# A change to a kernel

A Trainium2 kernel in raw Bass. Each change is traced through the code before it is run; then its result is given, and at the end why.

## The inputs

From the reference program:

~~~python
D_MODEL = 1024
BATCH = 1
SEQ = 512
DEPTH = 1
CONV_CH = D_MODEL
CONV_WIDTH = 31
N_HEADS = 16
HEAD_DIM = 64
ATTN_DIM = N_HEADS * HEAD_DIM
DILATION_GROUPS = ((128, 1), (512, 4), (2048, 16))
ATTN_BLOCK = 128
D_FF = 2816
FFN_CONV_WIDTH = 3
EPS = 1e-6
SPLITS = (2 * CONV_CH, 2 * CONV_CH + ATTN_DIM, 2 * CONV_CH + 2 * ATTN_DIM, 2 * CONV_CH + 3 * ATTN_DIM)
IN_COLS = 2 * CONV_CH + 3 * ATTN_DIM + 2 * D_MODEL
DEPTH_2 = 2
CHUNK = 64
Q_BLOCK = 128
N_MIXERS = 3
HEAD_DIM_2 = D_MODEL // N_HEADS
INNER = N_HEADS * HEAD_DIM_2
IDX_HEADS = 8
IDX_DIM = 64
TOPK_MAX = 256
DIFF_HEADS = N_HEADS // 2
DIFF_DIM = HEAD_DIM_2
ROPE_THETA = 10000.0
LN_EPS = 1e-5
RMS_EPS = 1e-5
ALPHA = (2.0 * DEPTH_2) ** 0.25
BETA = (8.0 * DEPTH_2) ** -0.25
A_IN = 4 * INNER + IDX_HEADS * IDX_DIM + IDX_HEADS + IDX_DIM
B_IN = 4 * INNER
C_IN = 4 * INNER
_drawn_inputs = setup_inputs
def setup_inputs(seed=0):
    out = dict(first_inputs(seed))
    for name, value in second_inputs(seed + 1).items():
        if name != "x":
            out[name + "_2"] = value
    return out
def setup_inputs(seed=0):
    import zlib
    import numpy as np
    out = dict(_drawn_inputs(seed))
    spreads = {}
    factors = {'gate_b': 8.0, 'conv_b': 3.847, 'q_norm_g': 3.914, 'k_norm_g': 3.407, 'ffn_conv_b': 3.867}
    for name, (base, spread) in spreads.items():
        noise = np.random.default_rng([zlib.crc32(name.encode()), seed]).standard_normal(out[name].shape)
        drawn = base * np.exp(spread * noise) if base else spread * noise
        out[name] = __import__('jax').numpy.asarray(drawn.astype(out[name].dtype))
    for name, factor in factors.items():
        out[name] = (out[name] * factor).astype(out[name].dtype)
    return out
~~~

## The kernel

This version passes the check below. Parts that the changes do not touch are left out, as marked.

~~~python
from contextlib import ExitStack
import concourse.bass as bass
import numpy as np
from concourse import mybir
F32 = mybir.dt.float32
F32R = mybir.dt.float32r
ALU = mybir.AluOpType
ACT = mybir.ActivationFunctionType
AX = mybir.AxisListType
P = 128
SEQ = 512
TT = SEQ // P
D = 1024
KT = D // P
HEADS = 16
HD = 64
# ... lines 17 to 19 left out
FT = FF // P
FCW = 3
IH = 8
# ... lines 23 to 25 left out
LN_EPS = 1e-5
ALPHA = 4.0 ** 0.25
SLAB = KT * P
SLOTS = 4
BIG = 1e30
MARK = -3e38
CREDIT = 8
# ... lines 33 to 40 left out
SLAB0, _n = {}, 0
for _name, _count in PHASES:
    SLAB0[_name] = _n
# ... lines 44 to 51 left out
TILE0, _n = {}, 8
for _name, _count in TILES:
    TILE0[_name] = _n
    _n += _count
PHASE_SLABS = dict(PHASES)
X0, X_TURNS, X_FREE = {}, {}, {}
# ... lines 58 to 60 left out
    X0[_name], X_TURNS[_name] = _hi, _turn
    X_FREE[_name] = SLAB_END[_after] if _after else 0
# ... lines 63 to 99 left out
def program(nc, x, wstream, consts, small, lnv, out):
    with ExitStack() as ctx:
# ... lines 102 to 104 left out
        def sem(name):
            if name not in sems:
                sems[name] = ctx.enter_context(nc.semaphore(name))
            return sems[name]
        PSUM = ctx.enter_context(nc.psum_tensor("PSUM", [P, 8, SEQ], F32))
        W_HI = fixed("W_HI", [P, SLOTS, SLAB], F32R)
        W_LO = fixed("W_LO", [P, SLOTS, SLAB], F32R)
        X_HI = fixed("X_HI", [P, KT, SEQ], F32R)
        X_LO = fixed("X_LO", [P, KT, SEQ], F32R)
        GATE_A = fixed("GATE_A", [P, KT, SEQ])
        GATE_B = fixed("GATE_B", [P, KT, SEQ])
# ... lines 116 to 121 left out
        row_ms = fixed("row_sums", [P, 2 * TT])
        qscale = fixed("qscale", [P, 1])
        X_SCALED = GATE_B[:, :, :].rearrange("p k s -> p (k s)").rearrange("p (t d) -> p t d", t=TT)
        RESIDUAL = GATE_B[:, :, :].rearrange("p k s -> p (k s)").rearrange("p (t d) -> p t d", t=TT)
        X_TOKENS = GATE_A[:, :, :].rearrange("p k s -> p (k s)").rearrange("p (t d) -> p t d", t=TT)
# ... lines 127 to 129 left out
        with nc.sbuf_tensor("O_HI", [P, TT, D], F32R) as O_HI:
            with nc.sbuf_tensor("O_LO", [P, TT, D], F32R) as O_LO:
# ... lines 132 to 137 left out
        with nc.sbuf_tensor("CONV_IN", [P, KT, SEQ + CW - 1], F32) as CONV_IN:
            pass
        CONV_LO = conv.enter_context(nc.sbuf_tensor("CONV_LO", [P, KT, SEQ], F32R))
        conv.enter_context(nc.sbuf_tensor("pad", [P, KT, CW - 1], F32))
# ... lines 142 to 146 left out
        CONV_SQ = CONV_IN[:, :, 0:SEQ]
        conv.close()
        att = scope.enter_context(ExitStack())
        def attention_buffer(name, shape, dt=F32):
            return att.enter_context(nc.sbuf_tensor(name, shape, dt))
        QK_HI = attention_buffer("QK_HI", [P, 2, 2, SEQ], F32R)
        QK_LO = attention_buffer("QK_LO", [P, 2, 2, SEQ], F32R)
        V_HI = attention_buffer("V_HI", [P, TT, 2, P], F32R)
        V_LO = attention_buffer("V_LO", [P, TT, 2, P], F32R)
        PROBS = attention_buffer("PROBS", [P, 2, 10 * P])
        PT_HI = attention_buffer("PT_HI", [P, 2, PT_BLOCKS, P], F32R)
        PT_LO = attention_buffer("PT_LO", [P, 2, PT_BLOCKS, P], F32R)
        soft_stats = attention_buffer("soft_stats", [P, 3, TT, 2])
        INVERSE = attention_buffer("INVERSE", [P, SEQ])
# ... lines 161 to 163 left out
        def index_buffer(name, shape, dt=F32):
            return ix.enter_context(nc.sbuf_tensor(name, shape, dt))
        INDEX_Q = index_buffer("INDEX_Q", [P, TT, SEQ])
        INDEX_KW = index_buffer("INDEX_KW", [P, TT, IH + HD])
        INDEX_KW_T = index_buffer("INDEX_KW_T", [P, SEQ])
        INDEX_K = index_buffer("INDEX_K", [P, TT, P])
# ... lines 170 to 178 left out
        def stick_buffer(name, shape, dt=F32):
            return stick.enter_context(nc.sbuf_tensor(name, shape, dt))
        STICK_QK_HI = stick_buffer("STICK_QK_HI", [P, 2, 2, SEQ], F32R)
        STICK_QK_LO = stick_buffer("STICK_QK_LO", [P, 2, 2, SEQ], F32R)
        STICK_V_HI = stick_buffer("STICK_V_HI", [P, TT, P], F32R)
        STICK_V_LO = stick_buffer("STICK_V_LO", [P, TT, P], F32R)
        STICK_LOGS = stick_buffer("STICK_LOGS", [P, 2, TRI_W + P])
        STICK_HI = stick_buffer("STICK_HI", [P, 2, TRI_W], F32R)
        STICK_LO = stick_buffer("STICK_LO", [P, 2, TRI_W], F32R)
        TRIANGLES = stick_buffer("TRIANGLES", [P, 4, P], F32R)
        NORM_GAINS = stick_buffer("NORM_GAINS", [P, 2, D])
        norm_stats = stick_buffer("norm_stats", [P, TT, 2, 6])
        mean_var = stick_buffer("mean_var", [P, TT, 2])
# ... lines 192 to 194 left out
        FFN_HI = ffn.enter_context(nc.sbuf_tensor("FFN_HI", [P, FT, SEQ], F32R))
        FFN_LO = ffn.enter_context(nc.sbuf_tensor("FFN_LO", [P, FT, SEQ], F32R))
# ... lines 197 to 212 left out
        def o_part(k):
            return slice(k * P, (k + 1) * P)
# ... lines 215 to 217 left out
        w_neg, slab_done = sem("w_neg"), sem("slab_done")
        tile_free = sem("tile_free")
# ... lines 220 to 223 left out
        ident = cst("ident")
# ... lines 225 to 236 left out
        def pair_turns(eng, pair):
            for i in range(PAIRS):
                pair(i, i % 2, first=i == 0, last=i == PAIRS - 1)
        block = ctx.enter_context(nc.Block())
        @block.sync
        def _(sp):
            for t in range(TT):
                sp.dma_start(X_TOKENS[:, t, :], x[t * P:(t + 1) * P, :]).then_inc(x_in[t], 16)
            sp.dma_start(CONST[:, :], consts).then_inc(const_in, 16)
            sp.dma_start(SMALLS[:, :], small).then_inc(const_in, 16)
# ... lines 247 to 255 stand in the diff
                r = n % SLOTS
                pool.wait_ge(w_hi_in[r], 16 * (n // SLOTS + 1))
                pool.tensor_scalar(W_LO[:, r, :], W_HI[:, r, :].bitcast(F32), -1.0, 0.0, ALU.mult, ALU.add)\
                    .then_inc(w_neg, 1)
                pool.wait_ge(w_neg, n + 1)
                pool.dma_start(W_LO[:, r, :], wstream[n], accum_op=ALU.add).then_inc(w_lo_in[r], 16)
            pool.memset(zero[:, :], 0.0).then_inc(sem("filled"), 1)
            for n in range(SLABS):
                if n >= SLOTS:
# ... lines 265 to 270 left out
        def _(pe):
            def slab_ready(n):
                pe.wait_ge(w_lo_in[n % SLOTS], 16 * (n // SLOTS + 1))
            def mm3(o, lh, ll, rh, rl, start, stop):
                pe.matmul(o, lh, rh, start=start, stop=False)
                pe.matmul(o, lh, rl, start=False, stop=False)
                return pe.matmul(o, ll, rh, start=False, stop=stop)
            def transpose_x(name, src, ready):
                for t in range(TT):
                    pe.wait_ge(*ready(t))
                    for k in range(KT):
                        mm = pe.transpose(PSUM[:, k, t * P:(t + 1) * P], src[:, t, k * P:(k + 1) * P], ident)
                        if t == TT - 1:
                            mm.then_inc(sem("x_turned"), 1)
            def x_ready(name, least=0):
                return lambda k: pe.wait_ge(sem("x_lo"), X0[name] + max(k, least) + 1)
            def f_phase(name, ready, hi=lambda k: X_HI[:, k, :], lo=lambda k: X_LO[:, k, :], upper=0):
                s0, t0 = SLAB0[name], TILE0[name]
                def turn(i, first):
                    for j in range(4):
                        s = (s0 + 4 * i + j) % SLOTS
                        slab_ready(s0 + 4 * i + j)
                        pe.wait_ge(tile_free, t0 - upper if first else t0 + 4 * i + j - 3)
                        for k in range(KT):
                            w = slice(k * P, (k + 1) * P)
                            if first and j == 0:
                                ready(k)
                            mm = mm3(PSUM[:, j, :], W_HI[:, s, w], W_LO[:, s, w], hi(k), lo(k),
                                     k == 0, k == KT - 1)
                        mm.then_inc(slab_done, 1)
# ... lines 301 to 309 stand in the diff
                        k = 2 * n + kk
                        if ready:
                            ready(k)
                        for t in range(TT):
                            a, w = slice(t * P, (t + 1) * P), slice(kk * SEQ, (kk + 1) * SEQ)
# ... lines 315 to 324 stand in the diff
                for i in range(0, turns):
                    for c in range(2):
                        t_half(4 * c, s0 + 8 * i + 4 * c, KT, X_HI, X_LO, t0 + 8 * i + 4 * c - 4)
            def slab_quarter(n, part, s0, bank, free):
                s = (s0 + n) % SLOTS
                if part == 0:
                    slab_ready(s0 + n)
                    pe.wait_ge(tile_free, free)
                for k in range(2 * part, 2 * part + 2):
                    w = slice(k * P, (k + 1) * P)
                    mm = mm3(PSUM[:, bank, :], W_HI[:, s, w], W_LO[:, s, w], X_HI[:, k, :], X_LO[:, k, :],
# ... lines 336 to 338 left out
            def softmax_attention(a, name, table, early):
                s0, t0 = SLAB0[name], TILE0[name]
# ... lines 341 to 343 left out
                def turn_qk(i):
                    for j in range(2):
# ... lines 346 to 348 left out
                        for t in range(TT):
                            mm = pe.transpose(PSUM[:, TURN_BANK[j], t * P:(t + 1) * P], QKV[:, j, t, o_part(i)], ident)
                        mm.then_inc(sem(f"{a}_turned"), 1)
                def scores(i, q):
# ... lines 353 to 356 left out
                    for part in range(3):
                        l, r = (QK_LO if part == 2 else QK_HI), (QK_LO if part == 1 else QK_HI)
                        for h in range(2):
                            d = slice(h * HD, (h + 1) * HD)
                            mm = pe.matmul(PSUM[:, SCORE_BANK[q % 2][h], 0:n], l[d, par, 0, c], r[d, par, 1, 0:n],
                                           start=part == 0, stop=part == 2)
                    mm.then_inc(sem(f"{a}_scores"), 1)
                def turn_p(i, q):
                    after(pe, f"{a}_exp", 8 * i + 2 * q + 2)
                    for h in range(2):
                        bank = TURN_BANK[q if q < 2 else h]
# ... lines 368 to 377 left out
                        for kb in range(q + 1):
                            k = PROB_AT[q] + kb * P
                            mm = pe.transpose(PSUM[:, bank, at + kb * P:at + (kb + 1) * P], PROBS[:, h, k:k + P], ident)
# ... lines 381 to 436 left out
            def stick_attention():
# ... lines 438 to 467 left out
                def values(i, h):
# ... lines 469 to 471 left out
                    for kb in range(TT):
                        w = slice(TRI_AT[kb], TRI_AT[kb] + SEQ - kb * P)
                        mm = mm3(PSUM[:, VALUE_BANK, kb * P:], STICK_V_HI[:, kb, :], STICK_V_LO[:, kb, :], STICK_HI[:, h, w],
                                 STICK_LO[:, h, w], kb == 0, kb == TT - 1)
                    mm.then_inc(sem("c_pv"), 1)
                def pair(i, par, first, last):
                    def quarters(j, a, b):
# ... lines 479 to 482 left out
                        for k in range(2 * a, 2 * b):
                            w = slice(k * P, (k + 1) * P)
                            mm = mm3(PSUM[:, STICK_SLAB_BANK, :], W_HI[:, s, w], W_LO[:, s, w], X_HI[:, k, :], X_LO[:, k, :],
# ... lines 486 to 517 left out
            for k in range(KT):
                pe.wait_ge(sem("conv_sq"), k + 1)
                mm = pe.matmul(PSUM[:, 4, :], cst("ones"), CONV_SQ[:, k, :], start=k == 0, stop=k == KT - 1)
            mm.then_inc(sem("conv_ms"), 1)
            pe.wait_ge(sem("conv_mean"), 1)
            t_half(4, SLAB0["v_tail"], KT, X_HI, X_LO, TILE0["v_tail"])
            f_phase("conv_out", lambda k: pe.wait_ge(sem("conv_lo"), k + 1), lambda k: CONV_HI[:, k, :],
                    lambda k: CONV_LO[:, k, :], upper=4)
            pe.wait_ge(tile_free, TILE0["gates"])
# ... lines 527 to 554 stand in the diff
                for t in range(TT):
                    src = INDEX_Q[:, t, k * P:(k + 1) * P] if k < TT else INDEX_K[:, t, :]
                    mm = pe.transpose(PSUM[:, k, t * P:(t + 1) * P], src, ident)
                mm.then_inc(sem("i_turned"), 1)
            give(pe, "i_scores")
            pe.wait_ge(tile_free, TILE0["x_idx"] + 5)
            for u in range(3 * IH):
                qb, h = u // IH + 1, u % IH
                r = slice(h % 2 * HD, h % 2 * HD + HD)
                need(pe, "i_relu", u - 3)
                pe.matmul(PSUM[:, u % 4, 0:(qb + 1) * P], INDEX_Q_T[r, h // 2, qb * P:(qb + 1) * P],
                          INDEX_K_T[r, 0:(qb + 1) * P], start=True, stop=True).then_inc(sem("i_scores"), 1)
# ... lines 567 to 573 stand in the diff
                s = (SLAB0["qk_b"] + j) % SLOTS
                slab_ready(SLAB0["qk_b"] + j)
                for k in range(KT):
                    w = slice(k * P, (k + 1) * P)
                    ready(k)
                    mm = mm3(PSUM[:, j, :], W_HI[:, s, w], W_LO[:, s, w], X_HI[:, k, :], X_LO[:, k, :],
                             k == 0, k == KT - 1)
                mm.then_inc(slab_done, 1)
            s0 = SLAB0["v_b"]
            t_half(4, s0, KT, X_HI, X_LO, TILE0["qk_b"])
            need(pe, "c_qk_lo", 2)
            t_half(0, s0 + 4, KT, X_HI, X_LO, TILE0["qk_b"])
            give(pe, "c_z", "c_r", "c_pv")
# ... lines 587 to 593 stand in the diff
                act.wait_ge(slab_done, X_FREE[name])
                for k in range(KT):
                    act.wait_ge(sem("x_turned"), X_TURNS[name] + k + 1)
                    act.activation(X_HI[:, k, :], PSUM[:, k, :], ACT.Copy,
                                   scale=scale[:, k:k + 1] if scale is not None else 1.0).then_inc(sem("x_hi"), 1)
            def root_mean_squares(src, scratch, nth, ready):
                for t in range(TT):
                    act.wait_ge(*ready(t))
# ... lines 602 to 605 left out
                        .then_inc(sem("root"), 1)
            def load_root_table():
                act.activation(warm[:, :], zero[:, :], ACT.Sqrt).then_inc(sem("warmed"), 1)
            def copy_tokens(name, j0, turns=None, first_bank=0):
                s0 = SLAB0[name]
                turns = turns or PHASE_SLABS[name] // 8
                for i in range(0, turns):
                    for c in range(2):
                        act.wait_ge(slab_done, s0 + 8 * i + 4 * c + 4)
                        for t in range(TT):
                            dst = QKV[:, bass.ds(i + j0, 1), t, c * SEQ:(c + 1) * SEQ]
                            bank = (first_bank + 4 * c) % 8 + t
                            act.activation(dst, PSUM[:, bank:bank + 1, :], ACT.Copy).then_inc(tile_free, 1)
            def attention(a, sq, sk, name, table, early):
# ... lines 620 to 637 left out
                def pt_hi(i, q, h=None):
# ... lines 639 to 641 left out
                    if h is None:
                        dst, src = pt_block(PT_HI, slice(0, 2), q), \
                            PSUM[:, TURN_BANK[q], 0:2 * n].rearrange("p (h b c) -> p h b c", h=2, c=P)
                    else:
                        dst, src = pt_block(PT_HI, h, q), PSUM[:, TURN_BANK[h], 0:n].rearrange("p (b c) -> p b c", c=P)
# ... lines 647 to 727 left out
                gates(PAIRS, 1)
                out_hi(i)
            def layer_root(nth):
# ... lines 731 to 738 stand in the diff
            act.wait_ge(const_in, 32)
            copy_x("n1", sml("g1"))
            s0 = SLAB0["glu"]
            for i in range(0, 4):
                for m in range(2):
                    tile = bass.ds(2 * i + m, 1)
                    act.wait_ge(slab_done, s0 + 4 * i + 2 * m + 1)
# ... lines 746 to 790 left out
                act.activation(X_HI[:, k, :], GATE_A[:, k, :], ACT.Copy, scale=0.5).then_inc(sem("x_hi"), 1)
            load_root_table()
            root_mean_squares(RESIDUAL, X_TOKENS, 1, lambda t: (tile_free, TILE0["w_out"] + TT + t + 1))
# ... lines 794 to 796 left out
            for i in range(0, FT // 2):
# ... lines 798 to 806 left out
                    need(act, "up_conv", 8 * i + 4 * m + 2)
                    act.activation(FFN_CONV[:, 2 * m, :], FFN_CONV[:, 2 * m, :], ACT.Silu).then_inc(sem("up_silu"), 1)
                for m in range(2):
# ... lines 810 to 826 stand in the diff
                act.activation(dst, PSUM[:, k, :], ACT.Copy).then_inc(tile_free, 1)
            give(act, "i_relu")
            for u in range(3 * IH):
                n = (u // IH + 2) * P
                need(act, "i_scores", u + 1)
                need(act, "i_acc", u - 3)
                act.activation(INDEX_RELU[:, u % 4, 0:n], PSUM[:, u % 4, 0:n], ACT.Relu, scale=HD ** -0.5)\
# ... lines 834 to 840 left out
                act.wait_ge(sem("x_turned"), X_TURNS["n4"] + k + 1)
# ... lines 842 to 877 left out
                act.activation(X_HI[:, k, :], O_T[:, k, :], ACT.Copy).then_inc(sem("x_hi"), 1)
# ... lines 879 to 909 left out
        def _(dve):
            def lo_x(name, scale):
                for k in range(KT):
                    dve.wait_ge(sem("x_hi"), X0[name] + k + 1)
                    dve.scalar_tensor_tensor(X_LO[:, k, :], PSUM[:, k, :],
                                             scale[:, k:k + 1] if scale is not None else 1.0,
                                             X_HI[:, k, :].bitcast(F32), ALU.mult, ALU.subtract)\
                        .then_inc(sem("x_lo"), 1)
# ... lines 918 to 938 stand in the diff
                    for h in range(2):
                        dve.scalar_tensor_tensor(HEAD_BIAS[:, h, :], cst("dist"), cst("slopes")[:, 2 * i + h:2 * i + h + 1],
                                                 cst("nlnw"), ALU.mult, ALU.add).then_inc(sem("a_hb"), 1)
# ... lines 942 to 970 left out
                def pt_lo(i, q, h=None):
# ... lines 972 to 974 left out
                    if h is None:
                        src = PSUM[:, TURN_BANK[q], 0:2 * n].rearrange("p (h b c) -> p h b c", h=2, c=P)
                    else:
                        src = PSUM[:, TURN_BANK[h], 0:n].rearrange("p (b c) -> p b c", c=P)
                    dve.tensor_tensor(pt_block(PT_LO, both, q), src, pt_block(PT_HI, both, q).bitcast(F32),
                                      ALU.subtract).then_inc(sem(f"{a}_pt_lo"), 1)
                def gate(n):
# ... lines 982 to 988 left out
                    else:
                        after(dve, "b_gate", n + 1)
                        bank = OUT_BANK if early and n == 1 else SLAB_BANK
# ... lines 992 to 1062 left out
            def rope(src, heads, cos, sin, n):
# ... lines 1064 to 1072 left out
                    dve.wait_ge(step, 4 * n - 4)
                dve.tensor_tensor(a, v, c, ALU.mult).then_inc(step, 1)
                dve.tensor_tensor(b, v, s, ALU.mult).then_inc(step, 1)
# ... lines 1076 to 1117 stand in the diff
            step = sem("conv_step")
            for i in range(0, KT // 2):
                dve.wait_ge(tile_free, TILE0["glu"] + 4 * i + 4)
                for m in range(2):
                    v, g = CONV_IN[:, bass.ds(2 * i + m, 1), CW - 1:], CONV[:, bass.ds(2 * i + m, 1), :]
                    dve.tensor_tensor(v, v, g, ALU.mult).then_inc(sem("glu_mul"), 1)
                for tap in range(CW):
                    for m in range(2):
                        acc = CONV[:, bass.ds(2 * i + m, 1), :]
                        src = CONV_IN[:, bass.ds(2 * i + m, 1), tap:tap + SEQ]
# ... lines 1128 to 1168 left out
            for j in range(2):
                for t in range(TT):
                    v = QKV[:, j, t, :].rearrange("p (h e) -> p h e", e=HD)
                    dve.tensor_tensor(v, v, dup(head_ms[:, j * TT + t, :], HD), ALU.mult).then_inc(sem("q_normal"), 1)
            dve.wait_ge(sem("q_normal"), 8)
            attention("a", st_q, st_k, lambda q, h: HEAD_BIAS[:, h, (3 - q) * P:], "gates", A_QUARTERS, 0)
            def mix_lo(k):
                dve.wait_ge(sem("x_hi"), X0["mix"] + k + 1)
                dve.scalar_tensor_tensor(X_LO[:, k, :], GATE_A[:, k, :], 0.5, X_HI[:, k, :].bitcast(F32), ALU.mult,
                                         ALU.subtract).then_inc(sem("x_lo"), 1)
            s0 = SLAB0["attn_out"]
            for k in range(KT):
                g = GATE_A[:, k, :]
                dve.wait_ge(slab_done, s0 + k + 1)
                dve.scalar_tensor_tensor(GATE_B[:, k, :], GATE_B[:, k, :], 1.0, PSUM[:, k % 4, :], ALU.add, ALU.mult)\
                    .then_inc(sem("y_b"), 1)
                dve.wait_ge(sem("y_b"), k + 1)
                dve.tensor_tensor(g, g, GATE_B[:, k, :], ALU.add).then_inc(sem("mixed"), 1)
                dve.wait_ge(sem("mixed"), k + 1)
                dve.sem_inc(tile_free, 1)
                if k:
# ... lines 1190 to 1197 stand in the diff
                for m in range(2):
                    for v in range(2):
                        b, n = 2 * m + v, 4 * m + 2 * v
# ... lines 1201 to 1211 left out
                for m in range(2):
                    need(dve, "up_silu", 2 * i + m + 1)
                    dve.tensor_tensor(FFN_CONV[:, 2 * m + 1, :], FFN_CONV[:, 2 * m + 1, :], FFN_CONV[:, 2 * m, :], ALU.mult)\
                        .then_inc(sem("u_mul"), 1)
                for m in range(2):
                    need(dve, "u_hi", 2 * i + m + 1)
# ... lines 1218 to 1225 stand in the diff
            for t in range(TT):
                rope(INDEX_Q[:, t, :], IH, trig("cos", t), trig("sin", t), t).then_inc(sem("rope_step"), 1)
            dve.wait_ge(tile_free, TILE0["idx"] + 6)
            for t in range(TT):
                rope(INDEX_KW[:, t, IH:], 1, trig("cos", t), trig("sin", t), TT + t).then_inc(sem("rope_step"), 1)
# ... lines 1231 to 1266 left out
            dve.tensor_scalar(MASK[:, :], MASK[:, :], MARK, BIG, ALU.not_equal, ALU.mult).then_inc(sem("masked"), 1)
            dve.wait_ge(tile_free, TILE0["kv2"] + 8)
# ... lines 1269 to 1271 left out
                        .then_inc(sem("rope_step"), 1)
            dve.wait_ge(sem("rope_step"), 4 * 16)
            dve.wait_ge(sem("masked"), 1)
# ... lines 1275 to 1290 stand in the diff
                                         STICK_QK_HI[:, par, j, :].bitcast(F32), ALU.mult, ALU.subtract)\
                    .then_inc(sem("c_qk_lo"), 1)
                need(dve, "c_qk_lo", 2 * i + j + 1)
# ... lines 1294 to 1342 left out
            def stick_pair(i, par, first, last):
# ... lines 1344 to 1359 left out
                if last:
                    for k in range(3):
                        stick_out_lo(k)
                    split_weights(i, 1)
                    for k in range(3, KT - 1):
                        stick_out_lo(k)
# ... lines 1366 to 1375 stand in the diff
    count = (dist >= 0) * ((dist <= 128) * 1.0 + (dist % 4 == 0) + (dist % 16 == 0))
    valid = count > 0
    c = {
        "ident": np.eye(P), "ones": np.ones((P, P)),
# ... lines 1380 to 1393 left out
def t_slabs(w, n=SEQ):
    kts = w.shape[0] // P
# ... lines 1396 to 1398 left out
def weight_stream(i):
    w_in, wa, wb, up = i["w_in"][0], i["w_in_a_2"][0], i["w_in_b_2"][0], i["w_up"][0]
# ... lines 1401 to 1405 left out
    parts = [
# ... lines 1407 to 1445 left out
~~~

## The check

Each version is built for the chip and then run in the instruction-level simulator with its race detector on. The run must end, and the outputs must be finite and agree with the reference within bounds. A version can fail by a data race, a semaphore race, a deadlock, NaN or inf, wrong values, a read of memory that it has not written, or a refusal by the build. The simulator fills memory that was never written with NaN and refuses most reads of bytes that still belong to an earlier tile.

## Change 1, to the kernel above

~~~diff
--- before.py
+++ after.py
@@ -247,9 +247,12 @@
             sp.wait_ge(tile_free, TILE0["attn_out"] + 8)
             sp.dma_start(RESIDUAL, x.rearrange("(t p) d -> p t d", p=P)).then_inc(sem("res_in"), 16)
             for t in range(TT):
-                sp.wait_ge(sem("normed"), TT + t + 1)
-                sp.dma_start(out[t * P:(t + 1) * P, :], RESIDUAL[:, t, :]).then_inc(sem("stored"), 16)
-            sp.wait_ge(sem("stored"), 16 * TT)
+                parts = 2 if t == TT - 1 else 1
+                for n in range(parts):
+                    c = slice(n * D // parts, (n + 1) * D // parts)
+                    sp.wait_ge(sem("normed"), TT + t + n + 1)
+                    sp.dma_start(out[t * P:(t + 1) * P, c], RESIDUAL[:, t, c]).then_inc(sem("stored"), 16)
+            sp.wait_ge(sem("stored"), 16 * (TT + 1))
         @block.gpsimd
         def _(pool):
             def remainder(n):
@@ -301,9 +304,19 @@
                 turn(0, True)
                 for i in range(1, PHASE_SLABS[name] // 4):
                     turn(i, False)
-            def t_half(bank, s0, kts, hi, lo, free, ready=None):
+            def t_half(bank, s0, kts, hi, lo, free, ready=None, tokens=None, aside=None):
                 pe.wait_ge(tile_free, free)
-                for n in range(kts // 2):
+                def products(n, t):
+                    s = (s0 + n) % SLOTS
+                    for kk in range(2):
+                        k = 2 * n + kk
+                        if ready and t == 0:
+                            ready(k)
+                        a, w = slice(t * P, (t + 1) * P), slice(kk * SEQ, (kk + 1) * SEQ)
+                        lh, ll = (hi[:, t, o_part(k)], lo[:, t, o_part(k)]) if hi is O_HI else (hi[:, k, a], lo[:, k, a])
+                        mm = mm3(PSUM[:, bank + t, :], lh, ll, W_HI[:, s, w], W_LO[:, s, w], k == 0, k == kts - 1)
+                    return mm
+                def slab(n):
                     s = (s0 + n) % SLOTS
                     slab_ready(s0 + n)
                     for kk in range(2):
@@ -315,10 +328,24 @@
                             lh, ll = (hi[:, t, o_part(k)], lo[:, t, o_part(k)]) if hi is O_HI else (hi[:, k, a], lo[:, k, a])
                             mm = mm3(PSUM[:, bank + t, :], lh, ll, W_HI[:, s, w], W_LO[:, s, w], k == 0, k == kts - 1)
                     mm.then_inc(slab_done, 1)
-            def t_phase(name, ready=None, kts=KT, hi=X_HI, lo=X_LO, first_bank=0):
+                for n in range(kts // 2 - (2 if tokens else 0)):
+                    if aside and n == aside[0]:
+                        aside[1]()
+                    slab(n)
+                if tokens:
+                    for t in range(TT):
+                        for n in (kts // 2 - 2, kts // 2 - 1):
+                            if t == 0:
+                                slab_ready(s0 + n)
+                            mm = products(n, t)
+                            if t == TT - 1:
+                                mm.then_inc(slab_done, 1)
+                        if t < TT - 1:
+                            mm.then_inc(sem(tokens), 1)
+            def t_phase(name, ready=None, kts=KT, hi=X_HI, lo=X_LO, first_bank=0, tokens=None, aside=None):
                 s0, t0, n = SLAB0[name], TILE0[name], kts // 2
                 t_half(first_bank, s0, kts, hi, lo, t0 - first_bank, ready)
-                t_half(4 - first_bank, s0 + n, kts, hi, lo, t0)
+                t_half(4 - first_bank, s0 + n, kts, hi, lo, t0, tokens=tokens, aside=aside)
             def t_loop(name, turns):
                 s0, t0 = SLAB0[name], TILE0[name]
                 pe.wait_ge(tile_free, t0)
@@ -527,28 +554,36 @@
             softmax_attention("a", "gates", A_QUARTERS, 0)
             f_phase("attn_out", lambda k: pe.wait_ge(sem("a_ol"), k + 1), lambda k: O_HI[:, :, o_part(k)],
                     lambda k: O_LO[:, :, o_part(k)])
-            t_phase("w_out", x_ready("mix"), first_bank=4)
+            t_phase("w_out", x_ready("mix"), first_bank=4, tokens="w_out_token")
             transpose_x("n2", X_TOKENS, lambda t: (sem("x_scaled"), TT + t + 1))
             f_phase("up", x_ready("n2"))
-            t_phase("down", lambda k: pe.wait_ge(sem("u_lo"), k + 1 + CREDIT), FT, FFN_HI, FFN_LO, first_bank=4)
-            transpose_x("n3", RESIDUAL, lambda t: (tile_free, TILE0["idx"]))
+            def turn_residual(ks, bank, ready):
+                for t in range(TT):
+                    pe.wait_ge(tile_free, ready(t))
+                    for k in ks:
+                        mm = pe.transpose(PSUM[:, bank + k - ks[0], t * P:(t + 1) * P], RESIDUAL[:, t, k * P:(k + 1) * P], ident)
+                        if t == TT - 1:
+                            mm.then_inc(sem("x_turned"), 1)
+            t_phase("down", lambda k: pe.wait_ge(sem("u_lo"), k + 1 + CREDIT), FT, FFN_HI, FFN_LO, first_bank=4,
+                    tokens="down_token", aside=(4, lambda: turn_residual(range(0, 4), 4, lambda t: TILE0["down"] + t + 1)))
             s0, t0 = SLAB0["idx"], TILE0["idx"]
-            t_half(0, s0, KT, X_HI, X_LO, t0, x_ready("n3", 3))
+            t_half(4, s0, KT, X_HI, X_LO, t0 - 4, x_ready("n3", 3),
+                   aside=(1, lambda: turn_residual(range(4, 8), 0, lambda t: TILE0["down"] + 4 + t + 1)))
             s, n = (s0 + 4) % SLOTS, IH + HD
             slab_ready(s0 + 4)
             for k in range(KT):
                 w = slice(k * n, (k + 1) * n)
-                mm = mm3(PSUM[0:n, 4, :], W_HI[:, s, w], W_LO[:, s, w], X_HI[:, k, :], X_LO[:, k, :],
+                mm = mm3(PSUM[0:n, 0, :], W_HI[:, s, w], W_LO[:, s, w], X_HI[:, k, :], X_LO[:, k, :],
                          k == 0, k == KT - 1)
             mm.then_inc(slab_done, 1)
             s0, t0, i0 = SLAB0["q2"], TILE0["q2"], TILE0["idx"]
-            t_half(0, s0, KT, X_HI, X_LO, i0 + 4)
+            t_half(4, s0, KT, X_HI, X_LO, i0 + 4)
             pe.wait_ge(tile_free, i0 + 5)
             for t in range(TT):
-                mm = pe.transpose(PSUM[:, 5, t * n:(t + 1) * n], INDEX_KW_T[0:n, t * P:(t + 1) * P],
+                mm = pe.transpose(PSUM[:, 1, t * n:(t + 1) * n], INDEX_KW_T[0:n, t * P:(t + 1) * P],
                                   CONST[0:n, C_AT["ident"].start:C_AT["ident"].start + n])
             mm.then_inc(sem("i_kw"), 1)
-            t_half(4, s0 + 4, KT, X_HI, X_LO, t0)
+            t_half(0, s0 + 4, KT, X_HI, X_LO, t0)
             pe.wait_ge(tile_free, TILE0["x_idx"])
             pe.wait_ge(sem("i_roped"), TT + 1)
             for k in range(TT + 1):
@@ -567,7 +602,7 @@
             need(pe, "i_relu", 3 * IH)
             t_loop("kv2", 2)
             softmax_attention("b", "g2", B_QUARTERS, B_EARLY)
-            t_phase("out_a", lambda k: pe.wait_ge(sem("b_ol"), k + 1), hi=O_HI, lo=O_LO)
+            t_phase("out_a", lambda k: pe.wait_ge(sem("b_ol"), k + 1), hi=O_HI, lo=O_LO, tokens="out_a_token")
             transpose_x("n4", X_TOKENS, lambda t: (sem("x_scaled"), 2 * TT + t + 1))
             ready = x_ready("n4", 1)
             for j in range(2):
@@ -587,7 +622,7 @@
             pe.wait_ge(tile_free, TILE0["stick"])
             pe.wait_ge(sem("c_tables"), 4)
             stick_attention()
-            t_phase("out_b", x_ready("c"))
+            t_phase("out_b", x_ready("c"), tokens="out_b_token")
         @block.scalar
         def _(act):
             def copy_x(name, scale):
@@ -731,8 +766,9 @@
                 act.wait_ge(sem("b_ol" if nth == 1 else "x_lo"), KT if nth == 1 else X0["c"] + KT)
                 act.dma_start(NORM_GAINS[:, :, :], lnv[:, nth - 1, :].partition_broadcast(P)).then_inc(sem("ln_in"), 16)
                 load_root_table()
-                act.wait_ge(sem("variance"), nth)
-                act.activation(mean_var[:, :, 1:2], mean_var[:, :, 1:2], ACT.Sqrt).then_inc(sem("ln_root"), 1)
+                for t in range(TT):
+                    act.wait_ge(sem("variance"), TT * (nth - 1) + t + 1)
+                    act.activation(mean_var[:, t, 1:2], mean_var[:, t, 1:2], ACT.Sqrt).then_inc(sem("ln_root"), 1)
             act.wait_ge(sem("filled"), 2)
             load_root_table()
             root_mean_squares(X_TOKENS, X_SCALED, 0, lambda t: (x_in[t], 16))
@@ -810,17 +846,20 @@
                     need(act, "u_mul", 2 * i + m + 1)
                     act.activation(FFN_HI[:, bass.ds(2 * i + m, 1), :], FFN_CONV[:, 2 * m + 1:2 * m + 2, :], ACT.Copy)\
                         .then_inc(sem("u_hi"), 1)
-            copy_x("n3", None)
+            act.wait_ge(slab_done, X_FREE["n3"])
+            for k in range(KT):
+                act.wait_ge(sem("x_turned"), X_TURNS["n3"] + k + 1)
+                act.activation(X_HI[:, k, :], PSUM[:, (k + 4) % KT, :], ACT.Copy).then_inc(sem("x_hi"), 1)
             s0 = SLAB0["idx"]
             act.wait_ge(slab_done, s0 + 4)
             for t in range(TT):
-                act.activation(INDEX_Q[:, t, :], PSUM[:, t, :], ACT.Copy).then_inc(tile_free, 1)
+                act.activation(INDEX_Q[:, t, :], PSUM[:, 4 + t, :], ACT.Copy).then_inc(tile_free, 1)
             act.wait_ge(slab_done, s0 + 5)
-            act.activation(INDEX_KW_T[0:IH + HD, :], PSUM[0:IH + HD, 4, :], ACT.Copy).then_inc(tile_free, 1)
+            act.activation(INDEX_KW_T[0:IH + HD, :], PSUM[0:IH + HD, 0, :], ACT.Copy).then_inc(tile_free, 1)
             act.wait_ge(sem("i_kw"), 1)
-            act.activation(INDEX_KW[:, :, :], PSUM[:, 5, 0:TT * (IH + HD)].rearrange("p (t n) -> p t n", t=TT),
+            act.activation(INDEX_KW[:, :, :], PSUM[:, 1, 0:TT * (IH + HD)].rearrange("p (t n) -> p t n", t=TT),
                            ACT.Copy).then_inc(tile_free, 1)
-            copy_tokens("q2", 0)
+            copy_tokens("q2", 0, first_bank=4)
             for k in range(TT + 1):
                 act.wait_ge(sem("i_turned"), k + 1)
                 dst = INDEX_Q_T[:, k, :] if k < TT else INDEX_K_T[:, :]
@@ -918,21 +957,23 @@
             def lo_sbuf(src, name, k):
                 dve.wait_ge(sem("x_hi"), X0[name] + k + 1)
                 dve.tensor_tensor(X_LO[:, k, :], src, X_HI[:, k, :].bitcast(F32), ALU.subtract).then_inc(sem("x_lo"), 1)
-            def rms_scale(src, dst, nth):
-                for t in range(TT):
-                    dve.wait_ge(sem("root"), TT * nth + t + 1)
-                    dve.reciprocal(row_ms[:, 4 + t:5 + t], row_ms[:, 4 + t:5 + t]).then_inc(sem("inv_root"), 1)
-                    dve.wait_ge(sem("inv_root"), TT * nth + t + 1)
-                    dve.tensor_scalar(dst[:, t, :], src[:, t, :], row_ms[:, 4 + t:5 + t], None, ALU.mult)\
-                        .then_inc(sem("x_scaled"), 1)
-            def add_residual(name, first_bank=0):
+            def rms_scale(src, dst, nth, t):
+                dve.wait_ge(sem("root"), TT * nth + t + 1)
+                dve.reciprocal(row_ms[:, 4 + t:5 + t], row_ms[:, 4 + t:5 + t]).then_inc(sem("inv_root"), 1)
+                dve.wait_ge(sem("inv_root"), TT * nth + t + 1)
+                dve.tensor_scalar(dst[:, t, :], src[:, t, :], row_ms[:, 4 + t:5 + t], None, ALU.mult)\
+                    .then_inc(sem("x_scaled"), 1)
+            def token_done(name, c, t):
                 n = PHASE_SLABS[name] // 2
-                for c in range(2):
+                if c == 0 or t == TT - 1:
                     dve.wait_ge(slab_done, SLAB0[name] + n * (c + 1))
-                    for t in range(TT):
-                        r = RESIDUAL[:, t, c * SEQ:(c + 1) * SEQ]
-                        bank = (first_bank + 4 * c) % 8 + t
-                        dve.tensor_tensor(r, PSUM[:, bank, :], r, ALU.add).then_inc(tile_free, 1)
+                else:
+                    dve.wait_ge(sem(name + "_token"), t + 1)
+            def add_residual(name, c, t, first_bank=0):
+                token_done(name, c, t)
+                r = RESIDUAL[:, t, c * SEQ:(c + 1) * SEQ]
+                bank = (first_bank + 4 * c) % 8 + t
+                dve.tensor_tensor(r, PSUM[:, bank, :], r, ALU.add).then_inc(tile_free, 1)
             def attention(a, sq, sk, bias, name, table, early):
                 t0 = TILE0[name]
                 def head_bias(i):
@@ -1076,42 +1117,38 @@
                 dve.wait_ge(step, 4 * n + 2)
                 dve.tensor_tensor(half(v, 0), half(a, 0), half(b, 1), ALU.subtract).then_inc(step, 1)
                 return dve.tensor_tensor(half(v, 1), half(a, 1), half(b, 0), ALU.add)
-            def layer_statistics(name, nth):
-                s0, f0 = SLAB0[name], TILE0[name]
-                for c in range(2):
-                    dve.wait_ge(slab_done, s0 + 4 * c + 4)
-                    for t in range(TT):
-                        r = RESIDUAL[:, t, c * SEQ:(c + 1) * SEQ]
-                        dve.scalar_tensor_tensor(r, r, ALPHA, PSUM[:, 4 * c + t, :], ALU.mult, ALU.add)\
-                            .then_inc(tile_free, 1)
-                    for t in range(TT):
-                        dve.wait_ge(tile_free, f0 + 4 * c + t + 1)
-                        dve.bn_stats(norm_stats[:, t, c, :], RESIDUAL[:, t, c * SEQ:(c + 1) * SEQ]).then_inc(sem("stats"), 1)
-                for t in range(TT):
-                    dve.wait_ge(sem("stats"), 8 * nth - 8 + 4 + t + 1)
-                    dve.bn_aggr(mean_var[:, t, :], norm_stats[:, t, :, :]).then_inc(sem("aggr"), 1)
-                dve.wait_ge(sem("aggr"), TT * nth)
-                dve.tensor_scalar(mean_var[:, :, 1:2], mean_var[:, :, 1:2], LN_EPS, None, ALU.add).then_inc(sem("variance"), 1)
-            def inverse_deviation(nth):
-                dve.wait_ge(sem("ln_root"), nth)
-                dve.reciprocal(mean_var[:, :, 1:2], mean_var[:, :, 1:2]).then_inc(sem("ln_inv"), 1)
-                dve.wait_ge(sem("ln_inv"), nth)
-            def centred_gain(nth):
+            def layer_part(name, nth, c, t):
+                f0, r = TILE0[name], RESIDUAL[:, t, c * SEQ:(c + 1) * SEQ]
+                token_done(name, c, t)
+                dve.scalar_tensor_tensor(r, r, ALPHA, PSUM[:, 4 * c + t, :], ALU.mult, ALU.add).then_inc(tile_free, 1)
+                dve.wait_ge(tile_free, f0 + 4 * c + t + 1)
+                dve.bn_stats(norm_stats[:, t, c, :], r).then_inc(sem("stats"), 1)
+            def layer_variance(nth, t):
+                dve.wait_ge(sem("stats"), 8 * nth - 8 + 4 + t + 1)
+                dve.bn_aggr(mean_var[:, t, :], norm_stats[:, t, :, :]).then_inc(sem("aggr"), 1)
+                dve.wait_ge(sem("aggr"), TT * (nth - 1) + t + 1)
+                dve.tensor_scalar(mean_var[:, t, 1:2], mean_var[:, t, 1:2], LN_EPS, None, ALU.add).then_inc(sem("variance"), 1)
+            def inverse_deviation(nth, t):
+                dve.wait_ge(sem("ln_root"), TT * (nth - 1) + t + 1)
+                dve.reciprocal(mean_var[:, t, 1:2], mean_var[:, t, 1:2]).then_inc(sem("ln_inv"), 1)
+                dve.wait_ge(sem("ln_inv"), TT * (nth - 1) + t + 1)
+            def centred_gain(nth, t):
                 dve.wait_ge(sem("ln_in"), 16 * nth)
-                for t in range(TT):
-                    r = RESIDUAL[:, t, :]
-                    dve.scalar_tensor_tensor(r, r, mean_var[:, t, 0:1], NORM_GAINS[:, 0, :], ALU.subtract, ALU.mult)\
-                        .then_inc(sem("gained"), 1)
-            def deviation_bias(nth):
-                for t in range(TT):
-                    r = RESIDUAL[:, t, :]
-                    dve.wait_ge(sem("gained"), TT * (nth - 1) + t + 1)
-                    dve.scalar_tensor_tensor(r, r, mean_var[:, t, 1:2], NORM_GAINS[:, 1, :], ALU.mult, ALU.add)\
+                r = RESIDUAL[:, t, :]
+                dve.scalar_tensor_tensor(r, r, mean_var[:, t, 0:1], NORM_GAINS[:, 0, :], ALU.subtract, ALU.mult)\
+                    .then_inc(sem("gained"), 1)
+            def deviation_bias(nth, t, parts=1):
+                dve.wait_ge(sem("gained"), TT * (nth - 1) + t + 1)
+                for n in range(parts):
+                    c = slice(n * D // parts, (n + 1) * D // parts)
+                    r = RESIDUAL[:, t, c]
+                    dve.scalar_tensor_tensor(r, r, mean_var[:, t, 1:2], NORM_GAINS[:, 1, c], ALU.mult, ALU.add)\
                         .then_inc(sem("normed"), 1)
             dve.sem_inc(tile_free, 8)
             dve.memset(eps[:, :], EPS).then_inc(sem("filled"), 1)
             dve.memset(CONV_IN[:, :, 0:CW - 1], 0.0).then_inc(sem("padded"), 1)
-            rms_scale(X_TOKENS, X_SCALED, 0)
+            for t in range(TT):
+                rms_scale(X_TOKENS, X_SCALED, 0, t)
             lo_x("n1", sml("g1"))
             dve.tensor_scalar(half_gate_b[:, :], sml("gate_b"), 0.5, None, ALU.mult).then_inc(sem("half_bias"), 1)
             dve.wait_ge(sem("padded"), 1)
@@ -1190,8 +1227,13 @@
                     mix_lo(k - 1)
             mix_lo(KT - 1)
             dve.wait_ge(sem("res_in"), 16)
-            add_residual("w_out", 4)
-            rms_scale(RESIDUAL, X_TOKENS, 1)
+            for t in range(TT):
+                add_residual("w_out", 0, t, 4)
+            for t in range(TT):
+                add_residual("w_out", 1, t, 4)
+                if t:
+                    rms_scale(RESIDUAL, X_TOKENS, 1, t - 1)
+            rms_scale(RESIDUAL, X_TOKENS, 1, TT - 1)
             lo_x("n2", sml("g2"))
             give(dve, "up_conv", "u_mul", "u_lo")
             for i in range(0, FT // 2):
@@ -1218,8 +1260,13 @@
                     u = bass.ds(2 * i + m, 1)
                     dve.tensor_tensor(FFN_LO[:, u, :], FFN_CONV[:, 2 * m + 1:2 * m + 2, :], FFN_HI[:, u, :].bitcast(F32),
                                       ALU.subtract).then_inc(sem("u_lo"), 1)
-            add_residual("down", 4)
-            lo_x("n3", None)
+            for c in range(2):
+                for t in range(TT):
+                    add_residual("down", c, t, 4)
+                for k in range(4 * c, 4 * c + 4):
+                    dve.wait_ge(sem("x_hi"), X0["n3"] + k + 1)
+                    dve.tensor_tensor(X_LO[:, k, :], PSUM[:, (k + 4) % KT, :], X_HI[:, k, :].bitcast(F32), ALU.subtract)\
+                        .then_inc(sem("x_lo"), 1)
             def trig(name, t):
                 return cst(name).rearrange("p (t e) -> p t e", e=32)[:, t, :]
             dve.wait_ge(tile_free, TILE0["idx"] + 4)
@@ -1275,16 +1322,25 @@
             def chosen(q, h):
                 return MASK[:, MB_AT[q]:MB_AT[q] + (q + 1) * P] if q else cst("chunk")
             attention("b", -(HD ** -0.5), 1.0, chosen, "g2", B_QUARTERS, B_EARLY)
-            layer_statistics("out_a", 1)
-            inverse_deviation(1)
+            def scaled(t):
+                inverse_deviation(1, t)
+                dve.tensor_scalar(X_TOKENS[:, t, :], RESIDUAL[:, t, :], mean_var[:, t, 0:1], mean_var[:, t, 1:2],
+                                  ALU.subtract, ALU.mult).then_inc(sem("x_scaled"), 1)
             for t in range(TT):
-                dve.tensor_scalar(X_TOKENS[:, t, :], RESIDUAL[:, t, :], mean_var[:, t, 0:1], mean_var[:, t, 1:2], ALU.subtract, ALU.mult)\
-                    .then_inc(sem("x_scaled"), 1)
+                layer_part("out_a", 1, 0, t)
+            for t in range(TT):
+                layer_part("out_a", 1, 1, t)
+                layer_variance(1, t)
+                if t:
+                    scaled(t - 1)
+            scaled(TT - 1)
             for k in range(KT):
                 dve.wait_ge(sem("x_gained"), k + 1)
                 lo_sbuf(O_T[:, k, :], "n4", k)
-            centred_gain(1)
-            deviation_bias(1)
+            for t in range(TT):
+                centred_gain(1, t)
+            for t in range(TT):
+                deviation_bias(1, t)
             def stick_qk_lo(i, par, j, bank):
                 need(dve, "c_qk_hi", 2 * i + j + 1)
                 dve.scalar_tensor_tensor(STICK_QK_LO[:, par, j, :], PSUM[:, bank, :], (HD ** -0.5, 1.0)[j],
@@ -1366,10 +1422,14 @@
                     stick_output(i, 1, 3 * i)
                     stick_out_lo(KT - 1)
             pair_turns(dve, stick_pair)
-            layer_statistics("out_b", 2)
-            centred_gain(2)
-            inverse_deviation(2)
-            deviation_bias(2)
+            for t in range(TT):
+                layer_part("out_b", 2, 0, t)
+            for t in range(TT):
+                layer_part("out_b", 2, 1, t)
+                layer_variance(2, t)
+                centred_gain(2, t)
+                inverse_deviation(2, t)
+                deviation_bias(2, t, 2 if t == TT - 1 else 1)
 def constants():
     p, s = np.arange(P)[:, None], np.arange(SEQ)[None, :]
     dist = (3 * P + p - s).astype(np.float64)
~~~

### Trace

**Step 1. Hunks in order.**
- Output DMAs on `sp`: the last token is stored in two halves. `normed` thresholds become `TT + t + n + 1`, and `stored` ends at 16*(TT+1).
- `t_half`: adds `products`, `slab`, `tokens` and `aside`. The last two slabs run token by token.
- `t_phase`: passes `tokens` and `aside` to its second half.
- PE main: `w_out`, `down`, `out_a` and `out_b` get token semaphores. `turn_residual` replaces `transpose_x("n3")`. The idx banks move to 4-7, 0 and 1, and q2 starts at bank 4.
- ACT `layer_root`: one root per token, over `variance` and `ln_root`.
- ACT n3 copy: reads bank `(k + 4) % KT`. The idx and q2 copies follow the moved banks.
- DVE helpers: `rms_scale`, `add_residual` and the layer functions become per token.
- DVE main: w_out, down, out_a and out_b interleave adds, scales and statistics.

**Step 2. Stores.** `deviation_bias(1, t)` gives `normed` 1..4. For nth=2, tokens 0, 1 and 2 give 5, 6 and 7, and token 3 gives 8 and 9. The waits are 5, 6, 7, then 8 for n=0 and 9 for n=1. There are five DMAs, so `stored` reaches 80 = 16*5. The DMA slices `c` equal the DVE slices. The counts agree.

**Step 3. Token path in `t_half`.** For `w_out`, kts=8, so slabs 0 and 1 run through `slab`. Then t=0 waits for slabs 2 and 3 and multiplies both into bank+0. `start` occurred at k=0 in slab 0 for each bank, and `stop` falls at k=7. At t=3, slab 2 increments `slab_done` after its last product, then slab 3 does. Tokens 0..2 increment `w_out_token` to 1, 2 and 3. Slots 2 and 3 (mod 4, offset by s0) are both resident with four slots, so pool need not refill either one. For `down`, kts=22: slabs 0..8 are plain, and 9 and 10 are by token. `token_done` waits t+1 for t<3 and the half's last `slab_done` for t=3. Does each wait prove the bank finished? The increment sits on the last matmul of that bank, and the Trainium skill's TensorE page says matmuls complete in program order, so it does.

**Step 4. w_out followed by n2.** The second half has first_bank=4, so it uses banks 4-4=0..3. DVE reads them in `add_residual("w_out", 1, t, 4)`: (4+4)%8+t = t. DVE order is now: add(1,0), add(1,1), `rms_scale(..., 0)`, add(1,2), `rms_scale(..., 1)`, add(1,3), scale 2, scale 3.
PE follows with `transpose_x("n2", X_TOKENS, lambda t: (sem("x_scaled"), TT + t + 1))`. For t=0 it waits for `x_scaled` >= 5, and then writes `PSUM[:, k, 0:128]` for every k in 0..7.
Does `x_scaled` = 5 imply that banks 2 and 3 are drained? It is raised by scale 0, which is issued before add(1,2) and add(1,3). Before the change every scale came after all eight adds, so 5 covered all banks; now it does not.

**Step 5. Looking for another edge.** PE has finished its own products for t=3 before any transpose, but that only orders PE with itself. add(1,3) waits for the same last `slab_done` that PE raises just before transposing, so the read of bank 3 starts no earlier than PE's move to the transposes. `transpose_x` is printed whole: its only wait is `pe.wait_ge(*ready(t))`. It has no `tile_free` wait. ACT's root for token 0 needs `tile_free` at w_out+TT+1, which is add(1,0) only, so it brings nothing about adds 2 and 3. Thus the PE write of bank 3, columns 0:128, and the DVE read of bank 3, columns 0:512, are unordered. The PSUM page also names TensorE writing while VectorE reads one bank and quadrant as a collision. Even t=1 (`x_scaled` 6, after add(1,2)) leaves bank 3 open.

**Step 6. down and `turn_residual`.** The aside at n==4 of the second half transposes into banks 4..7. For t=0 it waits for `TILE0["down"] + 1`, meaning add(0,0) has read bank 4. It then writes columns 0:128 of banks 4, 5, 6 and 7. add(0,1) reads bank 5 only afterwards, raising down+2. Nothing printed between slab 3 and the aside waits on DVE beyond that, so this is another unordered pair, though four slabs of time lie between. The second aside repeats it: t=0 waits for down+5 and writes banks 0..3 while adds (1,1..3) may be outstanding.

**Step 7. idx banks.** `t_half(4, ...)` starts over banks 4..7, which hold the n3 transposes. `x_ready("n3", 3)` waits for `x_lo` through k=3, and DVE has then read all four; ACT's copies precede via `x_hi`. That one is closed. The aside at n==1 precedes k=2 and 3, already ready; k=4 waits for `x_lo` 5, which follows x_turned 5 from that aside. No cycle. KW uses bank 0 after `x_lo` 8, so it is drained. `i_kw` goes into bank 1, likewise drained. q2's second half in banks 0..3 waits for TILE0["q2"], which includes both idx copies.

**Step 8. Deadlock over down.** DVE waits for `x_hi` of n3 between c=0 and c=1. ACT needs `x_turned`, from PE's aside, which needs only the c=0 adds. PE's remaining slabs need weights alone. The definition of X_FREE for n3 is partly left out, but even a wait for the end of down is reachable.

**Step 9. out_a and out_b.** out_a's second half is in banks 4..7. `scaled(0)` follows `layer_part(1, 1)`, and PE's n4 transposes of token 0 write banks 6 and 7 before parts (1,2) and (1,3) have to be read: the fault of step 4 again. In out_b no transposes follow. `variance` and `ln_root` count 1..8 with thresholds TT*(nth-1)+t+1, which match. ACT's root and DVE's reciprocal of `mean_var[:, t, 1:2]` are chained.

**Step 10. Weighing.** Counts, operands and slots hold. The first fault met is n2's transposes against the w_out adds on banks 2 and 3. It exists on every schedule as a missing order, and timing is tight for bank 3. The down, idx and out_a sites come later. Overwritten values would also be wrong, but the race detector should report the unordered PSUM access first. A data race is the forecast.

Verdict before the run: it fails with a data race (chance of passing: 5 in 100).

### Result

The version failed with a data race.

~~~text
PsumBankConflict: PSUM bank conflict (core 0): DVE READ(PSUM) and the earlier PE WRITE(PSUM) both use PSUM bank 2, partitions 0-31, and nothing orders them: the earlier instruction is PE instruction #2603 and engine DVE is only synchronized with PE instructions through #2588.
Prior Instruction I-4426 :  PE Matmult out=[dt.float32@PSUM_set+1024:[[4096, 128], [1, 128]]] in=[dt.float32@CONST_set:[[2064, 128], [1, 128]], dt.float32@GATE_A_set+256:[[4096, 128], [1, 128]]] start_tensor_calc=True stop_tensor_calc=True is_transpose=True tile_size=(128, 128) tile_position=(0, 0) 
Current Instruction I-13386 : DVE TensorTensor wait:S[w_out_token]>=3 out=[dt.float32@GATE_B_set+2560:[[4096, 128], [1, 512]]] in=[dt.float32@PSUM_set+1024:[[4096, 128], [1, 512]], dt.float32@GATE_B_set+2560:[[4096, 128], [1, 512]]] op=AluOpType.add  update:S[tile_free]++1
~~~

## Trying a fix

Step 4 found it: PE I-4426 is token 0's n2 transpose into bank 2; DVE I-13386, behind `w_out_token` 3, is add(1,2). Steps 6 and 9 name the same slip. Each transpose needs `tile_free` past every add on its banks.

~~~diff
--- before.py
+++ after.py
@@ -556,4 +556,5 @@
                     lambda k: O_LO[:, :, o_part(k)])
             t_phase("w_out", x_ready("mix"), first_bank=4, tokens="w_out_token")
+            pe.wait_ge(tile_free, TILE0["w_out"] + 2 * TT)
             transpose_x("n2", X_TOKENS, lambda t: (sem("x_scaled"), TT + t + 1))
             f_phase("up", x_ready("n2"))
@@ -566,8 +567,8 @@
                             mm.then_inc(sem("x_turned"), 1)
             t_phase("down", lambda k: pe.wait_ge(sem("u_lo"), k + 1 + CREDIT), FT, FFN_HI, FFN_LO, first_bank=4,
-                    tokens="down_token", aside=(4, lambda: turn_residual(range(0, 4), 4, lambda t: TILE0["down"] + t + 1)))
+                    tokens="down_token", aside=(4, lambda: turn_residual(range(0, 4), 4, lambda t: TILE0["down"] + TT)))
             s0, t0 = SLAB0["idx"], TILE0["idx"]
             t_half(4, s0, KT, X_HI, X_LO, t0 - 4, x_ready("n3", 3),
-                   aside=(1, lambda: turn_residual(range(4, 8), 0, lambda t: TILE0["down"] + 4 + t + 1)))
+                   aside=(1, lambda: turn_residual(range(4, 8), 0, lambda t: TILE0["down"] + 2 * TT)))
             s, n = (s0 + 4) % SLOTS, IH + HD
             slab_ready(s0 + 4)
@@ -604,4 +605,5 @@
             softmax_attention("b", "g2", B_QUARTERS, B_EARLY)
             t_phase("out_a", lambda k: pe.wait_ge(sem("b_ol"), k + 1), hi=O_HI, lo=O_LO, tokens="out_a_token")
+            pe.wait_ge(tile_free, TILE0["out_a"] + 2 * TT)
             transpose_x("n4", X_TOKENS, lambda t: (sem("x_scaled"), 2 * TT + t + 1))
             ready = x_ready("n4", 1)
~~~

The waits place n2 and n4 transposes after all eight reads of their phase, the first aside after four adds of `down` and the second after eight. No awaited add needs a transpose that its wait holds back: the c=1 adds of `down` follow `x_hi` from the first aside only. No count moves. What remains is a second fault behind this one, most likely in left-out lines such as `X_FREE` or the idx buffers. Chance of passing: 84 in 100.

The patched version passed the check.

The pass confirms that the four waits together close the order in `w_out`, `down` and `out_a` without deadlock; no run tested them singly, and the patched version was not run on a chip. The patch cures the fault and keeps the per-token sums and scales. It gives up some overlap: token 0's n2 transposes into banks 0 and 1, and its n4 transposes into banks 0 to 5, need no wait for the last two adds of their phase.

## Why change 1 failed

The deciding rule, that two engines on one bank need an order, is in the message. The Trainium skill's PSUM page says such overlap raises `PSUM_COLLISION` and corrupts reads. Before the change every scale followed all eight adds, so `x_scaled` alone ordered `transpose_x` for n2 and n4. The transpose could also overwrite unread sums. A run on a chip could end with that error or with wrong sums, since nothing keeps the two accesses apart (not run).

The trace in hindsight. The forecast was right. Steps 4 and 5 decided it: the scale count that `transpose_x` awaits had stopped covering the last adds, and no other wait did. The message shows one of the two banks named. The `TILES` totals and the table that sets `_after` for `X_FREE` are left out; step 7's closure through `TILE0["q2"]` and step 8 rest partly on them, and so do the counts of the patch's waits. The further races of steps 6 and 9 were not reached by the first run. The patched version orders those sites too, and its pass shows no second fault behind them.

To carry over. When per-token work is moved ahead of the remaining PSUM reads, check every wait on that token's semaphore: its value may have stood for all banks being drained, while the waiting transposes write every bank for a single token.
